# A change to a kernel

A Trainium2 kernel in raw Bass. Each change is traced through the code before it is run; then its result is given, and at the end why.

## The inputs

From the reference program:

~~~python
D_MODEL = 1024
BATCH = 1
SEQ = 256
DEPTH = 2
N_MIXERS = 2
N_MLSTM = (DEPTH + 1) // 2
N_HGRN = DEPTH // 2
CHUNK = 64
M_HEADS = 8
M_DV = D_MODEL // M_HEADS
M_DQK = M_DV // 2
M_QK = M_HEADS * M_DQK
M_V = M_HEADS * M_DV
M_PROJ = 2 * M_QK + 2 * M_V + 2 * M_HEADS
CONV_K = 4
IGATE_CAP = 15.0
HG_EXPAND = 128
HG_HEADS = D_MODEL // HG_EXPAND
HG_DK = HG_EXPAND
HG_DV = D_MODEL // HG_HEADS
HG_PROJ = 2 * HG_HEADS * HG_DK + 2 * D_MODEL
D_FF = 2816
N_EXPERTS = 8
TOP_K = 2
D_FF_EXPERT = D_FF // 2
EPS = 1e-6
NEG = -1e30
F_FLOOR = 1e-30
DEPTH_2 = 1
MEM_LEN = 256
MOBA_HEADS = 8
MOBA_HEAD_DIM = 64
MOBA_BLOCK = 256
MOBA_TOPK = 3
FOX_HEADS = 8
FOX_HEAD_DIM = 64
MEM_HEADS = 4
MEM_HEAD_DIM = 128
Q_BLOCK = 128
ROPE_THETA = 500000.0
ROPE_FRACTION_DIV = 4
N_BRANCHES = 3
D_FF_2 = ((-((-8 * D_MODEL) // 3)) + 255) // 256 * 256
NORM_EPS = 1e-6
MOBA_WIDTH = MOBA_HEADS * MOBA_HEAD_DIM
FOX_WIDTH = FOX_HEADS * FOX_HEAD_DIM
MEM_WIDTH = MEM_HEADS * MEM_HEAD_DIM
def setup_inputs(seed=0):
    out = dict(first_inputs(seed))
    for name, value in second_inputs(seed + 1).items():
        if name != "x":
            out[name + "_2"] = value
    return out
def setup_inputs(seed=0):
    import zlib
    import numpy as np
    out = dict(_drawn_inputs(seed))
    spreads = {}
    factors = {'norm1_w': 3.685,
     'norm2_w': 2.859,
     'm_i_bias': 8.0,
     'm_conv_b': 8.0,
     'm_norm_w': 6.537,
     'h_norm_w': 4.588,
     'g_q_moba_2': 4.199,
     'g_k_moba_2': 5.651,
     'g_q_fox_2': 4.697,
     'g_k_fox_2': 4.615,
     'g_q_mem_2': 8.0,
     'g_k_mem_2': 8.0,
     'g_mem_2': 5.847,
     'b_forget_2': 32.272}
    for name, (base, spread) in spreads.items():
        noise = np.random.default_rng([zlib.crc32(name.encode()), seed]).standard_normal(out[name].shape)
        drawn = base * np.exp(spread * noise) if base else spread * noise
        out[name] = jnp.asarray(drawn.astype(out[name].dtype))
    for name, factor in factors.items():
        out[name] = (out[name] * factor).astype(out[name].dtype)
    return out
~~~

## The kernel

This version passes the check below. Parts that the changes do not touch are left out, as marked.

~~~python
from contextlib import ExitStack
import numpy as np
import concourse.bass as bass
from concourse import mybir
SEQ, D = 256, 1024
KT = D // 128
TT = SEQ // 128
M_HEADS, M_DQK, M_DV = 8, 64, 128
M_QK, M_V = M_HEADS * M_DQK, M_HEADS * M_DV
H_HEADS, H_D = 8, 128
D_FF, N_EXPERTS = 2816, 8
D_GROUP = D_FF // 2
# ... lines 13 to 18 left out
N_RAW, N_HL = 3, 3
N_RAW_E = 6
UNIT = 2048
LEVELS = 7
V_NORM1, V_NORM2, V_C, V_CONVW, V_CONVB, V_MNORM, V_LB, V_HNORM, V_GMIX, V_GMEM, V_GFFN = \
    0, 16, 32, 40, 72, 80, 88, 96, 104, 112, 120
C_ID, C_CAUSAL, C_CAUSALT, C_COS, C_SIN, C_FOX, C_RANK, C_LEVEL = 0, 128, 256, 384, 400, 416, 434, 448
C_COLS = C_LEVEL + (LEVELS + 1) * 128
BRANCHES = ((0, A_HEADS, A_D, True, False), (A_HEADS, A_HEADS, A_D, True, True),
            (2 * A_HEADS, C_HEADS, C_D, False, False))
NORMED = ((0, 0, A_D, 0, 0, 0), (1, A_D, A_D, 0, 1, 1), (None, 4 * A_D + C_D, C_D, 2, 1, 2),
# ... lines 30 to 37 stand in the diff
E_TP = ((3, 6, 6), (14, 18, 18))
E_DOWN = ((7, 9), (19, 21))
E_BACK = ((8, 10), (20, 23))
# ... lines 41 to 52 left out
ATT_UNITS = (gate_units(0) + gate_units(1) + gate_units(2)
             + branch_units(0) + branch_units(1) + branch_units(2))
N_PAIRS = N_HEADS // 2
ATT_UNITS_IN = ((0, 1),) + tuple((u,) for u in range(2, 12))
ATT_INSIDE = 12
assert len(ATT_UNITS_IN) == N_PAIRS + 1 and len(ATT_UNITS) == ATT_INSIDE + 6
# ... lines 59 to 73 stand in the diff
    return 4 + h % 2
def t_bank_s(gh):
    return 2 * (gh % 2)
# ... lines 77 to 80 left out
          (9, 1): ((1, 2),), (10, 0): ((1, 3), (0, "o")), (10, 1): ((1, 4),), (11, 0): ((1, 5),), (11, 1): ((1, 6),),
          (12, 0): ((1, 7),), (12, 1): ((1, 8),), (13, 1): ((1, "o"),), (14, 1): ((0, "t"),), (16, 1): ((1, "t"),),
          (17, 1): ((1, "c"), (1, "g"))}
# ... lines 84 to 89 stand in the diff
    return 2 * ((PAIR_LEVELS + j % 2) % 4)
def h_step_bank(n):
    return 2 * ((PAIR_LEVELS + 2 + n % 2) % 4)
def shape_constants():
# ... lines 94 to 99 left out
    half = rot // 2
# ... lines 101 to 117 left out
def build(nc, t, out):
# ... lines 119 to 121 left out
    with ctx:
        ctx.enter_context(nc.allow_non_contiguous_dma(reason="small parameters"))
        def sb(name, shape, dt=fp):
            return ctx.enter_context(nc.sbuf_tensor(name, shape, dt))
        def sem(name):
            return ctx.enter_context(nc.semaphore(name))
# ... lines 128 to 131 left out
        AH = sb("AH", [128, KT, SEQ], fr)
        AL = sb("AL", [128, KT, SEQ], fr)
        HH = sb("HH", [128, 12, SEQ], fr)
        HL = sb("HL", [128, 12, SEQ], fr)
        acc = sb("acc", [128, 3, UNIT])
        GB = sb("GB", [128, 2, D])
        cst = sb("cst", [128, C_COLS])
        ones = sb("ones", [128, SEQ])
        identb = sb("identb", [128, 128], bf)
        maskb = sb("maskb", [128, 2, 128], bf)
        vec = sb("vec", [128, 128])
        adab = sb("adab", [128, 96])
        mod = sb("mod", [128, 4, KT])
        cond = sb("cond", [128, KT])
# ... lines 146 to 149 left out
        with ExitStack() as plain:
            AF = plain.enter_context(nc.sbuf_tensor("AF", [128, KT, SEQ], fp))
            TS = plain.enter_context(nc.sbuf_tensor("TS", [128, TT, D], fp))
            Z = plain.enter_context(nc.sbuf_tensor("Z", [128, 10240], fp))
# ... lines 154 to 158 left out
        ps = ctx.enter_context(nc.psum_tensor("ps", [128, 8, 512], fp))
# ... lines 160 to 178 left out
        raw_full = [sem(f"raw_full{i}") for i in range(N_RAW_E)]
        w_hi, w_lo = sem("w_hi"), sem("w_lo")
        w_used = sem("w_used")
        ada_used = sem("ada_used")
        ada_sum, gate_in, late_gate = sem("ada_sum"), sem("gate_in"), sem("late_gate")
        ps_free = sem("ps_free")
# ... lines 185 to 190 left out
        x_ready, x_part, tile_used, f_high = sem("x_ready"), sem("x_part"), sem("tile_used"), sem("f_high")
        sq_done = sem("sq_done")
        ts_ready, tp_done, a_ready = sem("ts_ready"), sem("tp_done"), sem("a_ready")
# ... lines 194 to 203 left out
        half_set, hn_half, mod_set = sem("half_set"), sem("hn_half"), sem("mod_set")
# ... lines 205 to 221 left out
        qk = Z[:, 0:2048].rearrange("p (k t) -> p k t", k=KT)
        vx = Z[:, 2048:2048 + TT * M_HEADS * 129].rearrange("p (i h e) -> p i h e", i=TT, h=M_HEADS)
        og = tok(Z[:, 4352:6400])
# ... lines 225 to 230 stand in the diff
        flatA = AF[:, :, :].rearrange("p k t -> p (k t)")
        flatT = TS[:, :, :].rearrange("p i n -> p (i n)")
        hq, hk, hb = acc[:, 0, :], acc[:, 1, :], acc[:, 2, :]
# ... lines 234 to 249 left out
        raw_at = [raw[:, i, :] for i in range(N_RAW)] + [acc[:, 0, :], acc[:, 2, :], Z[:, 2048:4096]]
# ... lines 251 to 262 left out
        ada_w = [t["ada_w"][l].rearrange("(k p) n -> k p n", p=128) for l in range(2)]
        m_in, m_out = wview(t["m_w_in"][0]), wview(t["m_w_out"][0])
# ... lines 265 to 271 left out
        class Walk:
# ... lines 273 to 278 left out
            def next_raw(self):
                s = self.slot
                self.slot = (s + 1) % self.depth
                self.uses[s] = self.uses[s] + 1
                return s, self.uses[s] * 16
# ... lines 284 to 287 left out
            def next_pair(self):
                p, b = self.pair, self.pb
                self.pair, self.pb = p + 1, (b + 1) % 4
                return p, 2 * b
# ... lines 292 to 302 left out
        E_COLS = [(512 * c, min(512, D_GROUP - 512 * c)) for c in range(3)]
        E_JOBS = [4 * E_COLS[j // 4][1] for j in range(12)] + JOBS[12:]
        LEAD = 2
        def at_least(eng, s, v):
            if not isinstance(v, int) or v > 0:
                eng.wait_ge(s, v)
        block = ctx.enter_context(nc.Block())
        @block.sync
        def _(sp):
            w = Walk()
            def load(w, src, n, view):
                slot, _ = w.next_raw()
                if slot in w.free_at:
                    s, v = w.free_at[slot]
                    sp.wait_ge(s, v)
                sp.dma_start(view(raw_at[slot][:, 0:n]), src).then_inc(raw_full[slot], 16)
                return slot
# ... lines 320 to 323 left out
            def m_unit(w, wm, k0, nk, c0, n=512):
                slot = load(w, wm[:, k0:k0 + nk, c0:c0 + n], nk * n, lambda r: r.rearrange("p (k n) -> p k n", k=nk))
                u, _ = w.next_unit()
                w.free_at[slot] = (w_lo, u + 1)
            def ada_unit(w, layer, chunk, k):
# ... lines 329 to 334 stand in the diff
                        m_unit(w, wm, k0, 4, c0 + 512 * c)
            def group(w, wg, wu, wd, side=lambda j: None):
                for c, (c0, n) in enumerate(COLS):
                    t_unit(w, wg, c0, n)
                    side(2 * c)
                    t_unit(w, wu, c0, n)
                    side(2 * c + 1)
                for c in range(2):
                    for n, (k0, nk) in enumerate(KS):
                        m_unit(w, wd, k0, nk, 512 * c)
                        side(12 + 3 * c + n)
            def expert(w, e, j0, j1, later=0):
# ... lines 347 to 349 left out
                units = [(wm, k0, 4, c0, n) for c0, n in E_COLS for wm in (wg, wu) for k0 in (0, 4)]
# ... lines 351 to 353 left out
            def half(w, names, e, side=lambda j: None):
                g, u, d = (t[n][0] for n in names)
                cut = slice(e * D_GROUP, (e + 1) * D_GROUP) if isinstance(e, int) else bass.ds(e * D_GROUP, D_GROUP)
                group(w, wview(g[:, cut]), wview(u[:, cut]), wview(d[cut, :]), side)
            for k in range(KT):
# ... lines 359 to 377 stand in the diff
            for u, unit in enumerate(units):
                unit()
                if u in H_ADA:
                    ada_unit(w, 1, 2, H_ADA.index(u))
# ... lines 382 to 396 left out
            sp.wait_ge(*w.free_at[N_RAW])
# ... lines 398 to 413 left out
            for i in range(TT):
                sp.wait_ge(out_ready, i + 2)
                sp.dma_start(out_rows[:, i, 512:D], X[:, i, 512:D]).then_inc(out_done, 16)
# ... lines 417 to 425 left out
        def _(act):
            steps = [0]
            def link(ins):
                steps[0] += 1
                ins.then_inc(act_step, 1)
                act.wait_ge(act_step, steps[0])
            act.dma_start(cst[:, C_ID:C_ID + 128], t["shape_consts"][:, C_ID:C_ID + 128]).then_inc(cst_in, 16)
# ... lines 433 to 443 left out
            act.activation(cond[:, :], vec[:, V_C:V_C + 8], ACT.Silu).then_inc(cond_set, 1)
            act.dma_start(cst[:, C_ID + 128:], t["shape_consts"][:, C_ID + 128:]).then_inc(cst_in, 16)
            def hi(w, n=UNIT):
                s, full = w.next_raw()
                u, h = w.next_unit()
                act.wait_ge(raw_full[s], full)
                at_least(act, w_used, u - N_HL + 1)
                act.activation(whi[:, h, 0:n], raw_at[s][:, 0:n], ACT.Copy).then_inc(w_hi, 1)
# ... lines 452 to 454 left out
            def skip_raw(w, n):
                for _ in range(n):
                    w.next_raw()
            roots = [0]
            def root(n, c0=0):
                roots[0] += 1
                act.wait_ge(root_in, roots[0])
                act.activation(rs[:, c0:c0 + n], rs[:, c0:c0 + n], ACT.Sqrt).then_inc(root_out, 1)
            halves_set = [0]
            def second_half(scale, shift=None, split=True):
# ... lines 465 to 468 left out
                for k in range(4):
                    src = ps[:, bank + k // 2, SEQ * (k % 2):SEQ * (k % 2) + SEQ]
                    if shift is None:
                        ins = act.activation(AF[:, 4 + k, :], src, ACT.Identity, scale=scale[:, 4 + k:5 + k])
                    else:
                        ins = act.activation(AF[:, 4 + k, :], src, ACT.Identity, bias=shift[:, 4 + k:5 + k],
                                             scale=scale[:, 4 + k:5 + k])
                if split:
# ... lines 477 to 486 stand in the diff
                        kk = 4 * q + k
                        act.activation(AH[:, kk, :], ps[:, bank + k // 2, SEQ * (k % 2):SEQ * (k % 2) + SEQ], ACT.Identity,
                                       scale=scale if isinstance(scale, float) else scale[:, kk:kk + 1]).then_inc(f_high, 1)
            def squares(src):
# ... lines 491 to 494 left out
            def first_squares(n):
                act.wait_ge(x_part, 3 * n + 1)
# ... lines 497 to 499 left out
            def second_squares(n):
                for i in range(TT):
                    act.wait_ge(x_part, 3 * n + 2 + i)
# ... lines 503 to 505 left out
            def group(w, side=lambda j: None, begin=0):
                first_unit, first_pb, done = w.unit - begin, w.pb, w.hidden
                def silu(c):
                    act.wait_ge(w_used, first_unit + 2 * c + 2)
                    at_least(act, hid_done, done + c - 1)
                    n, bank = 2 * COLS[c][1], 2 * ((first_pb + c) % 4)
                    act.activation(sil[:, c % 2, 0:n], ps[:, bank, 0:n], ACT.Silu).then_inc(silu_done, 1)
                for j in range(begin, 18):
                    hi(w, JOBS[j])
                    side(j)
                    if 3 <= j <= 13 and j % 2:
                        silu((j - 3) // 2)
                w.hidden = done + 6
                for _ in range(8):
                    w.next_pair()
# ... lines 521 to 528 left out
            def expert(v, e, tiles):
                first = v.unit - LEAD
                banks = [2 * ((v.pb + i) % 4) for i in range(E_PAIRS)]
                def silu(c):
                    act.wait_ge(w_used, first + 4 * c + 2)
# ... lines 534 to 630 left out
            def take(order):
                for kind in order:
                    if kind == "a":
                        skip_raw(w, 1)
                    else:
                        hi(w)
# ... lines 637 to 643 left out
            act.activation(rows[:, 3, :], rows[:, 3, :], ACT.Ln, bias=1.0).then_inc(g_act, 1)
            take(M_BEFORE[5:7])
            act.wait_ge(g_vec, 2)
            act.activation(rows[:, 7, :], rows[:, 7, :], ACT.Exp, scale=-1.0).then_inc(g_act, 1)
            take(M_BEFORE[7:9])
            for q in range(2):
                act.wait_ge(conv_done, q + 1)
                act.activation(qk[:, 4 * q:4 * q + 4, :], qk[:, 4 * q:4 * q + 4, :], ACT.Silu).then_inc(qk_silu, 1)
                take(M_BEFORE[9 + 2 * q:11 + 2 * q])
            def values_out(c):
# ... lines 654 to 660 left out
                act.sem_inc(ps_free, 1)
# ... lines 662 to 664 left out
            def output_gate(c):
                act.wait_ge(w_used, 10 + 2 * c)
                act.activation(og[:, :, 512 * c:512 * c + 512], ps[:, 6:8, :], ACT.Tanh, scale=0.5).then_inc(ogs_set, 1)
                act.wait_ge(ogs_set, c + 1)
                act.sem_inc(ps_free, 1)
# ... lines 670 to 679 left out
            for slot in range(M_HEADS + 1):
                if slot in (3, 7):
                    output_gate(slot // 4)
                if slot < M_HEADS:
# ... lines 684 to 688 left out
                    act.activation(em[:, h % 2, 256:384], ps[:, bank, 256:384], ACT.Exp, bias=gcol[:, 1, h:h + 1],
                                   scale=-1.0).then_inc(m_exp, 1)
                if slot == M_HEADS - 1:
                    root(8)
# ... lines 693 to 718 stand in the diff
            group(w, skip_ada, LEAD)
            act.wait_ge(h_vec, 1)
            act.activation(lbc[:, 0:8], lbc[:, 0:8], ACT.Exp).then_inc(h_act, 1)
# ... lines 722 to 725 left out
            act.dma_start(GB[:, 1, :], t["ada_b"][1:2, 5 * D:6 * D].to_broadcast([128, D])).then_inc(late_gate, 16)
# ... lines 727 to 735 left out
            def forget_out(c):
                src = h_unit_pair(2 * c)
                cut = slice(1024 * c, 1024 * c + 1024)
                if c == 0:
                    act.wait_ge(l_mm, H_STEPS.index((0, "c")) + 1)
                act.activation(flatA[:, cut].rearrange("p (b n) -> p b n", b=2), src, ACT.Sigmoid)
                act.activation(hk[:, cut].rearrange("p (b n) -> p b n", b=2), src, ACT.Sigmoid, scale=-1.0).then_inc(u_free, 1)
                act.wait_ge(u_free, 2 * c + 1)
                act.wait_ge(h_vec, 2)
                for k in range(4 * c, 4 * c + 4):
                    one = slice(SEQ * k, SEQ * k + SEQ)
                    ins = act.activation(flatA[:, one], flatA[:, one], ACT.Identity, bias=lbc[:, k:k + 1],
                                         scale=lbc[:, 8 + k:9 + k])
# ... lines 749 to 752 left out
            def query_out(c):
                src = h_unit_pair(2 * c + 1)
                act.activation(hq[:, 1024 * c:1024 * c + 1024].rearrange("p (b n) -> p b n", b=2), src, ACT.Silu)\
                   .then_inc(u_free, 1)
            def value_out(c):
                src = h_unit_pair(4 + c)
                act.activation(hv[:, :, 512 * c:512 * c + 512], src, ACT.Copy).then_inc(u_free, 1)
            def gate_out(c):
                src = h_unit_pair(6 + c)
                act.activation(og[:, :, 512 * c:512 * c + 512], src, ACT.Silu).then_inc(u_free, 1)
# ... lines 763 to 926 left out
        def _(pe):
            w = Walk()
            stage = [0]
            def pair(w):
                p, bank = w.next_pair()
                at_least(pe, ps_free, p - 3)
                return bank
# ... lines 934 to 956 left out
            def m_unit(w, bank, k0, nk, kts, sh=AH, sl=AL, s0=0, n=512, tiles=TT, t0=0, between=lambda: None,
                       by_tile=False):
                u, h = w.next_unit()
                if sh is AH:
                    input_half(k0 // 4)
                pe.wait_ge(w_lo, u + 1)
                wh = whi[:, h, 0:nk * n].rearrange("p (k n) -> p k n", k=nk)
                wl = wlo[:, h, 0:nk * n].rearrange("p (k n) -> p k n", k=nk)
                for i in range(tiles):
                    for k in range(nk):
                        kk = k0 + k
                        cut = slice(128 * (t0 + i), 128 * (t0 + i + 1))
                        ins = three(ps[:, bank + i, 0:n], sh[:, s0 + kk, cut], sl[:, s0 + kk, cut], wh[:, k, :], wl[:, k, :],
                                    kk == 0, kk == kts - 1)
                    if i == 0:
                        between()
                        if by_tile:
                            ins.then_inc(tile_used, 1)
                ins.then_inc(w_used, 1)
            def m_matrix(w, chunks, by_tile=False):
                for c in range(chunks):
                    bank = pair(w)
                    for k0 in (0, 4):
                        m_unit(w, bank, k0, 4, KT, by_tile=by_tile and c == chunks - 1 and k0 == 4)
            def keep_busy(w, n, bank=None):
                if bank is None:
                    at_least(pe, ps_free, w.pair - 3)
                    bank = 2 * w.pb
                for _ in range(n):
                    pe.matmul(ps[:, bank, 0:SEQ], ident, ones[:, :], start=True, stop=True)
            def transposes(w, before=0):
                stage[0] += 1
                keep_busy(w, before)
                for q in range(2):
                    pe.wait_ge(ts_ready, 2 * stage[0] - 1 + q)
# ... lines 992 to 1002 left out
            def ada_cols(bank, c0, sums, n0, n):
                for f in range(n):
                    ins = pe.matmul(ps[:, bank, c0 + f:c0 + f + 1], sums[:, n0 + 128 * f:n0 + 128 * (f + 1)],
                                    ones[:, 0:1], start=True, stop=True)
                return ins
            def ada_rows(bank, sums, n0):
                for c in range(2):
# ... lines 1010 to 1029 stand in the diff
                        if c == 0:
                            pe.wait_ge(hid_done, done + min(6, (k0 + nk + 1) // 2))
                        m_unit(w, bank, k0, nk, FT, HH, HL, by_tile=c == 1 and k0 == KS[-1][0])
                w.hidden = done + 6
# ... lines 1034 to 1043 left out
            def expert(w, e, tiles):
                def hidden_tp(bank, c):
                    pe.wait_ge(e_prod, 3 * e + c + 1)
                    for b in range(E_COLS[c][1] // 128):
                        for j in range(tiles):
                            c0 = SEQ * (b % 2) + 128 * j
# ... lines 1050 to 1154 left out
            pe.transpose(ps[:, bank + 1, 0:96], TS[0:96, 1, 128:256], cst[0:96, C_ID:C_ID + 96]).then_inc(rows_t, 1)
# ... lines 1156 to 1158 left out
            pe.wait_ge(ada_used, 6)
            keep_busy(w, 8)
            pe.wait_ge(ada_used, 8)
            ada_cols(ada_bank, 0, acc[:, 0, :], 0, 16).then_inc(ada_sum, 1)
# ... lines 1163 to 1178 left out
            for r, row in ((0, 5), (1, 7)):
                for i in range(TT):
                    ins = pe.transpose(ps[:, bank, 16 * r + 8 * i:16 * r + 8 * i + 8], rows[:, row, 128 * i:128 * (i + 1)],
                                       cst[0:8, C_ID:C_ID + 8])
            ins.then_inc(col_tp, 1)
            m_matrix(w, 1)
            def m_scores(h):
# ... lines 1186 to 1200 stand in the diff
                at_least(pe, head_out, h - 1)
                pe.wait_ge(m_pt, h + 1)
                p = pt[:, h % 2, :]
# ... lines 1204 to 1207 left out
            def m_gate_half(n):
                c, k0, i = n // 4, 4 * (n // 2 % 2), n % 2
                if i == 0:
                    if k0 == 0:
                        p, _ = w.next_pair()
                        if c:
                            pe.wait_ge(ps_free, p)
# ... lines 1215 to 1230 left out
            for slot in range(M_HEADS + 1):
# ... lines 1232 to 1237 left out
                if slot == M_HEADS - 1:
                    p, _ = w.next_pair()
                    pe.wait_ge(ps_free, p)
                    pe.wait_ge(ada_used, 16)
                    ada_rows(6, acc[:, 1, :], 0).then_inc(ada_sum, 1)
                if slot >= 1:
# ... lines 1244 to 1273 stand in the diff
            transposes(w, 16)
            keep_busy(w, 4)
# ... lines 1276 to 1278 left out
            def level_product(c, s):
# ... lines 1280 to 1285 left out
                else:
                    pe.wait_ge(l_kq, H_UPDATES.index((c, s)) + 1)
# ... lines 1288 to 1295 left out
            def value_product(c):
                n, last = H_STEPS.index((c, "o")), H_STEPS.index((c, 8))
                bank = h_step_bank(n)
                pe.wait_ge(l_free[n % 2], n // 2)
                pe.wait_ge(l_free[last % 2], last // 2 + 1)
                pe.wait_ge(l_free[(last + 1) % 2], (last + 1) // 2)
# ... lines 1302 to 1319 left out
            def gate_sums(c):
# ... lines 1321 to 1323 left out
                sums, n0 = ((acc[:, 1, :], 0), (late_sums, 1024))[c]
# ... lines 1325 to 1552 left out
        def _(dve):
# ... lines 1554 to 1556 left out
            def link(ins):
                steps[0] = steps[0] + 1
                ins.then_inc(vec_step, 1)
                dve.wait_ge(vec_step, steps[0])
# ... lines 1561 to 1563 left out
            def free(w, ins):
                w.next_pair()
                ins.then_inc(ps_free, 1)
                dve.wait_ge(ps_free, w.pair)
            def bank_of(w):
                return 2 * w.pb
            def lo(w, n=UNIT):
                s, _ = w.next_raw()
                u, h = w.next_unit()
                dve.wait_ge(w_hi, u + 1)
                dve.tensor_tensor(wlo[:, h, 0:n], raw_at[s][:, 0:n], whi[:, h, 0:n].bitcast(fp), ALU.subtract)\
                   .then_inc(w_lo, 1)
            def los(w, k):
                for _ in range(k):
                    lo(w)
            def ada_unit(w, sums, k):
                s, full = w.next_raw()
                at_least(dve, ada_used, w.ada)
                dve.wait_ge(raw_full[s], full)
                if k == 0:
                    ins = dve.tensor_scalar(sums, raw_at[s], cond[:, 0:1], None, ALU.mult)
                else:
# ... lines 1586 to 1591 stand in the diff
                    link(dve.tensor_scalar(m, ss[:, c0:c0 + n], 1.0 / width, EPS, ALU.mult, ALU.add))
                else:
                    link(dve.scalar_tensor_tensor(m, ss[:, 2:4], 1.0 / width, first, ALU.mult, ALU.add))
                dve.reciprocal(y, m).then_inc(root_in, 1)
                counts["root"] += 1
                dve.wait_ge(root_out, counts["root"])
# ... lines 1598 to 1601 left out
            counts = dict(half=0, set=0, high=0, root=0, sq=0, ts=0, tp=0, a=0)
            def normalise(src, by_parts=False):
                counts["sq"] += 2
                dve.wait_ge(sq_done, counts["sq"])
                if by_parts:
                    first = nt[:, 2:4]
                    link(dve.tensor_scalar(first, ss[:, 0:2], 1.0 / D, EPS, ALU.mult, ALU.add))
                    counts["sq"] += 2
                    dve.wait_ge(sq_done, counts["sq"])
# ... lines 1611 to 1613 left out
                for q in range(2):
                    for i in range(TT):
                        cut = slice(512 * q, 512 * q + 512)
# ... lines 1617 to 1624 stand in the diff
                        kk = 4 * q + k
                        dve.wait_ge(f_high, counts["high"] + 2 * (k // 2) + 2)
                        ins = dve.scalar_tensor_tensor(AL[:, kk, :], ps[:, bank + k // 2, SEQ * (k % 2):SEQ * (k % 2) + SEQ],
                                                       scale if isinstance(scale, float) else scale[:, kk:kk + 1],
                                                       AH[:, kk, :].bitcast(fp), ALU.mult, ALU.subtract)
                    counts["high"] += 4
                    ins.then_inc(a_ready, 1)
                    counts["a"] += 1
# ... lines 1633 to 1640 stand in the diff
                    if q:
                        counts["half"] += 1
                        counts["set"] += 1
                        dve.wait_ge(half_set, counts["set"])
                        assert w.pair == FEATURE_PAIRS[counts["half"] - 1]
                        w.next_pair()
                        dve.sem_inc(ps_free, 1)
# ... lines 1648 to 1652 left out
                    dve.wait_ge(tp_done, counts["tp"])
                    bank = bank_of(w)
                    for k in range(4):
                        kk = 4 * q + k
                        src = ps[:, bank + k // 2, SEQ * (k % 2):SEQ * (k % 2) + SEQ]
# ... lines 1658 to 1673 left out
                dve.wait_ge(a_ready, counts["a"])
            def norm_scale(scale_cols, norm_cols):
                link(dve.scalar_tensor_tensor(scl, scale_cols, 1.0, norm_cols, ALU.add, ALU.mult))
            def residual(w, c, used, gate=None, tile=None, s=None):
# ... lines 1678 to 1709 left out
                dve.sem_inc(ps_free, 1)
            def out_matrix(w, ahead, tile, units=(2, 4), ready=0):
                first = w.unit - LEAD - ready
                los(w, 2 - ready)
                residual(w, 0, first + units[0], GB[:, 0, :], s=x_part)
                ahead()
                residual(w, 1, first + units[1], GB[:, 0, :], tile, x_part)
            def columns(w, m0, layer, f0):
                bank = bank_of(w)
                free(w, dve.tensor_tensor(mod[:, m0:m0 + 2, :], ps[:, bank, 0:16].rearrange("p (a k) -> p a k", a=2),
                                          adab[:, 48 * layer + f0:48 * layer + f0 + 16].rearrange("p (a k) -> p a k", a=2),
                                          ALU.add))
# ... lines 1722 to 1735 stand in the diff
                n = 2 * COLS[c][1]
                free(w, dve.tensor_tensor(hid[:, c % 2, 0:n], sil[:, c % 2, 0:n], ps[:, bank + 1, 0:n], ALU.mult))
                hh = HH[:, 2 * c:2 * c + n // SEQ, :].rearrange("p k t -> p (k t)")
                hl = HL[:, 2 * c:2 * c + n // SEQ, :].rearrange("p k t -> p (k t)")
                link(dve.tensor_copy(hh, hid[:, c % 2, 0:n]))
# ... lines 1741 to 1758 stand in the diff
                            side(1, j)
                        evac_d(w, unit, 1, gate, None, None)
                        between()
                    else:
                        if not last:
                            los(w, LEAD)
                        evac_d(w, unit, 1, gate, tiles, s)
                w.hidden = done + 12
                return w
# ... lines 1768 to 1773 left out
            dve.tensor_copy(vec[:, :], ps[:, 0, 0:128]).then_inc(vec_set, 1)
# ... lines 1775 to 1783 left out
            dve.tensor_copy(identb[:, :], ident)
            dve.tensor_copy(maskb[:, :, :], cst[:, C_CAUSAL:C_CAUSAL + 256].rearrange("p (a n) -> p a n", a=2))\
# ... lines 1786 to 1793 stand in the diff
            dve.wait_ge(ada_sum, 1)
            columns(w, 0, 0, 0)
            norm_scale(mod[:, 1, :], vec[:, V_NORM1:V_NORM1 + 8])
# ... lines 1797 to 1805 left out
            dve.scalar_tensor_tensor(rows[:, 2, :], rows[:, 1, :], -1.0, rows[:, 1, :], ALU.mult, ALU.max).then_inc(g_vec, 1)
            take(M_BEFORE[4:6])
            dve.wait_ge(g_act, 1)
            link(dve.scalar_tensor_tensor(rows[:, 4, :], rows[:, 1, :], 0.0, rows[:, 3, :], ALU.min, ALU.subtract))
# ... lines 1810 to 1815 stand in the diff
                dve.wait_ge(w_used, 2 * q + 2)
                bank = bank_of(w)
# ... lines 1818 to 1840 left out
            dve.sem_inc(ps_free, 1)
# ... lines 1842 to 1863 left out
            def norm_heads(c):
                counts["sq"] += 1
                dve.wait_ge(sq_done, counts["sq"])
# ... lines 1867 to 1873 left out
            for slot in range(M_HEADS + 1):
# ... lines 1875 to 1880 left out
                if slot == M_HEADS - 1:
                    norm_heads(0).then_inc(hn_half, 1)
                take(M_SLOTS[slot])
            w.next_pair(), w.next_pair()
            dve.wait_ge(ada_sum, 2)
            dve.wait_ge(gate_in, 32)
# ... lines 1887 to 1907 stand in the diff
            dve.tensor_tensor(lbc[:, 0:8], vec[:, V_LB:V_LB + 8], vec[:, V_LB:V_LB + 8], ALU.subtract)\
               .then_inc(h_vec, 1)
            def first_columns():
# ... lines 1911 to 1917 stand in the diff
            link(dve.reciprocal(lbc[:, 8:16], lbc[:, 0:8]))
            link(dve.tensor_tensor(lbc[:, 0:8], lbc[:, 0:8], lbc[:, 8:16], ALU.mult))
            link(dve.tensor_tensor(lbc[:, 0:8], lbc[:, 0:8], lbc[:, 0:8], ALU.subtract))
            both(dve.tensor_scalar(lbc[:, 8:16], lbc[:, 0:8], -1.0, 1.0, ALU.mult, ALU.add), h_vec, 2)
            def decays(c):
                dve.wait_ge(f_set, c + 1)
                link(dve.tensor_scalar(h_decay(0, c), h_decay(0, c), F_FLOOR, None, ALU.max))
                for j in range(6):
                    two = h_decay(j, c).rearrange("p (n two) -> p n two", two=2)
                    link(dve.tensor_tensor(h_decay(j + 1, c), two[:, :, 0], two[:, :, 1], ALU.mult))
            def level_update(c, s):
# ... lines 1929 to 1949 left out
                dve.tensor_tensor(right, right, over_left.to_broadcast([128, n, b]), ALU.mult).then_inc(l_kq, 1)
            def level_mask(c, s):
# ... lines 1952 to 1957 left out
                c0 = C_LEVEL + 128 * (LEVELS - s)
# ... lines 1959 to 2157 left out
            def expert(v, e, tiles):
                first = v.unit - LEAD
                def product(c):
                    dve.wait_ge(e_silu, 3 * e + c + 1)
                    dve.wait_ge(w_used, first + 4 * c + 4)
                    _, _ = v.next_pair()
# ... lines 2164 to 2513 left out
~~~

## The check

Each version is built for the chip and then run in the instruction-level simulator with its race detector on. The run must end, and the outputs must be finite and agree with the reference within bounds. A version can fail by a data race, a semaphore race, a deadlock, NaN or inf, wrong values, a read of memory that it has not written, or a refusal by the build. The simulator fills memory that was never written with NaN and refuses most reads of bytes that still belong to an earlier tile.

## Change 1, to the kernel above

~~~diff
--- before.py
+++ after.py
@@ -30,8 +30,8 @@
           (3, 2 * A_D, A_D, 1, 0, 3), (4, 3 * A_D, A_D, 1, 1, 4), (6, 4 * A_D, C_D, 2, 0, 6))
 NORM_BEHIND = {entry[5]: n for n, entry in enumerate(NORMED)}
 PAIR_HEADS = 2 + 2 + 1 + 2 + 2 + 1 + 2 + 1
-PAIR_FFN = PAIR_HEADS + 2 + 2 + 2 + 2
-PAIR_LEVELS = PAIR_FFN + 16 + 1 + 2
+PAIR_FFN = PAIR_HEADS + 2 + 1 + 2 + 2
+PAIR_LEVELS = PAIR_FFN + 16 + 2 + 2
 PAIR_MOE = PAIR_LEVELS + 2 + 2 + 1 + 2 + 1 + 2
 E_PAIRS = 16
 E_GU = ((1, 2, 5), (12, 13, 16))
@@ -59,15 +59,14 @@
 def att_bank(u):
     return 6 if u < ATT_INSIDE else (0, 2, 6)[(u - ATT_INSIDE) % 3]
 FEATURE_TPS = (2, 4, 6, 8, 10, 12, 14, 22, 24)
-FEATURE_PAIRS = (3, PAIR_HEADS + 1, PAIR_FFN - 1, PAIR_FFN + 16 + 1 + 1,
+FEATURE_PAIRS = (3, PAIR_HEADS + 1, PAIR_FFN - 1, PAIR_LEVELS - 1,
                  PAIR_MOE - 7, PAIR_MOE + E_PAIRS * N_EXPERTS + 1, PAIR_MOE + E_PAIRS * N_EXPERTS + 2 + 2 + 1,
                  PAIR_FFN2 - 5, PAIR_FFN2 - 1)
 M_BEFORE = "wwaawwwwwwawawaa"
-M_SLOTS = ("a", "aw", "aw", "a", "aw", "a", "aw", "", "")
-M_AFTER = "aaa"
+M_SLOTS = ("a", "aw", "a", "aw", "a", "aw", "w", "", "")
 M_HALVES = ((0, 1), (2,), (3,), (4,), (5,), (6,), (7,), ())
-M_STREAM = M_BEFORE + "".join(M_SLOTS) + M_AFTER
-assert M_STREAM.count("a") == 16 and M_STREAM.count("w") == 14
+M_STREAM = M_BEFORE + "".join(M_SLOTS)
+assert M_STREAM.count("a") == 12 and M_STREAM.count("w") == 14
 def m_bank_s(h):
     return 2 * (h % 2)
 def m_bank_o(h):
@@ -84,6 +83,7 @@
 H_STEPS = tuple(step for at in sorted(H_PLAN) for step in H_PLAN[at])
 H_ADA = (2, 3, 4, 5, 9, 10, 13, 15)
 FFN_ADA = (0, 2, 4, 6, 8, 12, 14, 16)
+GATE_ADA = (3, 5, 7, 9)
 H_UPDATES = tuple(step for step in H_STEPS if step[1] in range(1, 9))
 assert len(H_ADA) == len(FFN_ADA) == 8
 def h_unit_bank(j):
@@ -225,6 +225,7 @@
         em = Z[:, 6400:7168].rearrange("p (b n) -> p b n", b=2)
         pt = Z[:, 7168:7936].rearrange("p (b n) -> p b n", b=2)
         rows = Z[0:8, 7936:7936 + 8 * SEQ].rearrange("p (r t) -> p r t", r=8)
+        high_row = Z[64:72, 7936 + 6 * SEQ:7936 + 7 * SEQ]
         hv = tok(Z[:, 2048:4096])
         at = Z[:, 6400:8448].rearrange("p (g n) -> p g n", g=16)
         ax = Z[:, 8448:9472].rearrange("p (h n) -> p h n", h=H_HEADS)
@@ -329,6 +330,11 @@
                 slot = load(w, ada_w[layer][k, :, chunk * UNIT:(chunk + 1) * UNIT], UNIT, lambda r: r)
                 w.ada += 1
                 w.free_at[slot] = (ada_used, w.ada)
+            def ada_two(w, layer, c0, m):
+                src = ada_w[layer][2 * m:2 * m + 2, :, c0:c0 + D].rearrange("k p n -> p k n")
+                slot = load(w, src, UNIT, lambda r: r.rearrange("p (k n) -> p k n", k=2))
+                w.ada += 1
+                w.free_at[slot] = (ada_used, w.ada)
             def m_matrix(w, wm, c0, chunks, kts=KT):
                 for c in range(chunks):
                     for k0 in range(0, kts, 4):
@@ -359,19 +365,25 @@
                 ada_unit(w, 0, 0, k)
             units = [lambda c=c: t_unit(w, m_in, 256 * c, 256) for c in range(4)]
             units += [lambda m=m: m_unit(w, m_in, 4 * (m % 2), 4, 2 * M_QK + 512 * (m // 2)) for m in range(8)]
-            units += [lambda m=m: m_unit(w, m_out, 4 * (m % 2), 4, 512 * (m // 2)) for m in range(4)]
+            units += [lambda m=m: m_unit(w, m_out, 4 * (m // 2), 4, 512 * (m % 2)) for m in range(4)]
             taken = 0
             for kind in M_STREAM:
-                if kind == "a":
-                    ada_unit(w, 0, w.ada // 8, w.ada % 8)
+                if kind == "a" and w.ada < 16:
+                    ada_unit(w, 0, 1, w.ada - 8)
+                elif kind == "a":
+                    ada_two(w, 0, 4 * D, w.ada - 16)
                 else:
                     units[taken]()
                     taken += 1
             for unit in units[taken:]:
                 unit()
+            def ffn_ada(e, j):
+                if j in FFN_ADA:
+                    ada_unit(w, 1, e, FFN_ADA.index(j))
+                if e == 0 and j in GATE_ADA:
+                    ada_two(w, 0, 5 * D, GATE_ADA.index(j))
             for e in range(2):
-                half(w, ("ffn_w_gate", "ffn_w_up", "ffn_w_down"), e,
-                     lambda j: ada_unit(w, 1, e, FFN_ADA.index(j)) if j in FFN_ADA else None)
+                half(w, ("ffn_w_gate", "ffn_w_up", "ffn_w_down"), e, lambda j: ffn_ada(e, j))
             units = [lambda c=c: t_unit(w, h_in, 256 * c, 256) for c in (4, 5, 0, 1, 6, 7, 2, 3)]
             units += [lambda m=m: m_unit(w, h_in, 4 * (m % 2), 4, 2 * D + 512 * (m // 2)) for m in range(8)]
             units += [lambda m=m: m_unit(w, h_out, 4 * (m // 2), 4, 512 * (m % 2)) for m in range(4)]
@@ -477,10 +489,10 @@
                     link(ins)
                     ins = act.activation(AH[:, 4:8, :], AF[:, 4:8, :], ACT.Copy)
                 ins.then_inc(half_set, 1)
-            def features_high(scale):
+            def features_high(scale, qs=(0, 1)):
                 n = halves_set[0]
-                halves_set[0] += 1
-                for q in range(2):
+                halves_set[0] += qs[-1]
+                for q in qs:
                     act.wait_ge(tp_done, FEATURE_TPS[n] - 1 + q)
                     bank = 2 * ((FEATURE_PAIRS[n] - 1 + q) % 4)
                     for k in range(4):
@@ -693,26 +705,30 @@
                 take(M_SLOTS[slot])
                 if slot >= 3:
                     squares_of(slot - 3)
-            take(M_AFTER)
             squares_of(M_HEADS - 2)
+            features_high(vec[:, V_MNORM:V_MNORM + 8], (0,))
             squares_of(M_HEADS - 1)
             root(8, 8)
-            features_high(vec[:, V_MNORM:V_MNORM + 8])
             his(w, 2)
+            features_high(vec[:, V_MNORM:V_MNORM + 8], (1,))
             def skip_ada(j):
                 if j in FFN_ADA:
                     skip_raw(w, 1)
+            def skip_first(j):
+                skip_ada(j)
+                if j in GATE_ADA:
+                    skip_raw(w, 1)
             for j in range(LEAD):
                 hi(w)
-                skip_ada(j)
+                skip_first(j)
                 if j == 0:
                     first_squares(0)
             second_squares(0)
             second_half(scl, mod[:, 2, :])
             act.dma_start(GB[:, 0, :], t["ada_b"][1:2, 2 * D:3 * D].to_broadcast([128, D])).then_inc(gate_in, 16)
             w.pair, w.pb = PAIR_FFN, PAIR_FFN % 4
-            group(w, skip_ada, LEAD)
-            w.next_pair()
+            group(w, skip_first, LEAD)
+            w.next_pair(), w.next_pair()
             for j in range(LEAD):
                 hi(w)
                 skip_ada(j)
@@ -1010,20 +1026,13 @@
                     ins = pe.matmul(ps[:, bank + c, :], ones[:, 0:128], sums[:, n0 + 512 * c:n0 + 512 * (c + 1)],
                                     start=True, stop=True)
                 return ins
-            def ada_gates(w, which):
-                for g in which:
-                    bank = pair(w)
-                    if g == 1:
-                        ada_cols(bank, 0, acc[:, 1, :], 1024, 8)
-                        ada_cols(bank, 8, acc[:, 2, :], 0, 8).then_inc(ada_sum, 1)
-                    else:
-                        ada_rows(bank, acc[:, 1 + g // 2, :], 512 * g).then_inc(ada_sum, 1)
-            def group(w):
+            def group(w, between=lambda: None):
                 done = w.hidden
                 for c, (_, n) in enumerate(COLS):
                     bank = pair(w)
                     t_unit(w, bank, n)
                     t_unit(w, bank + 1, n)
+                between()
                 for c in range(2):
                     bank = pair(w)
                     for k0, nk in KS:
@@ -1186,15 +1195,16 @@
                 bank = m_bank_s(h)
                 at_least(pe, m_pt, h - 1)
                 ro, kt = 64 * (h % 2), h // 2
-                pick = cst[0:8, C_ID + h:C_ID + h + 1].to_broadcast([8, 128])
-                M = rows[:, 6, :]
+                r0 = 64 - ro
+                pick = cst[r0:r0 + 8, C_ID + r0 + h:C_ID + r0 + h + 1].to_broadcast([8, 128])
+                M = high_row if r0 else rows[:, 6, :]
+                q, k = qk[ro:ro + 64, kt, :], qk[ro:ro + 64, 4 + kt, :]
                 pe.matmul(ps[:, bank, 0:256], pick, M, start=True, stop=False)
+                pe.matmul(ps[:, bank + 1, 0:256], k[:, 0:128], q, start=True, stop=True)
                 pe.matmul(ps[:, bank, 0:128], identb[:, :], maskb[:, 1, :], start=False, stop=True)
                 pe.matmul(ps[:, bank, 256:384], pick, M[:, 128:256], start=True, stop=False)
-                pe.matmul(ps[:, bank, 256:384], identb[:, :], maskb[:, 1, :], start=False, stop=True)
-                q, k = qk[ro:ro + 64, kt, :], qk[ro:ro + 64, 4 + kt, :]
-                pe.matmul(ps[:, bank + 1, 0:256], k[:, 0:128], q, start=True, stop=True)
-                pe.matmul(ps[:, bank + 1, 256:384], k[:, 128:256], q[:, 128:256], start=True, stop=True)\
+                pe.matmul(ps[:, bank + 1, 256:384], k[:, 128:256], q[:, 128:256], start=True, stop=True)
+                pe.matmul(ps[:, bank, 256:384], identb[:, :], maskb[:, 1, :], start=False, stop=True)\
                   .then_inc(m_sc, 1)
             def m_values(h):
                 bank = m_bank_o(h)
@@ -1244,30 +1254,37 @@
                     m_values(slot - 1)
             assert w.pair == PAIR_HEADS
             stage[0] += 1
-            for q in range(2):
-                bank = pair(w)
-                if q:
-                    keep_busy(w, 6, 0)
-                    pe.wait_ge(ts_ready, 2 * stage[0])
-                else:
-                    pe.wait_ge(hn_half, 1)
+            head_banks = pair(w), pair(w)
+            sum_bank = pair(w)
+            out_banks = pair(w), pair(w)
+            def normed_half(q):
+                bank = head_banks[q]
                 for k in range(4):
                     for i in range(TT):
                         ins = pe.transpose(ps[:, bank + k // 2, SEQ * (k % 2) + 128 * i:SEQ * (k % 2) + 128 * (i + 1)],
                                            TS[:, i, 512 * q + 128 * k:512 * q + 128 * (k + 1)], ident)
                 ins.then_inc(tp_done, 1)
-            pe.wait_ge(ps_free, PAIR_HEADS)
-            keep_busy(w, 5)
+            pe.wait_ge(hn_half, 1)
+            normed_half(0)
+            keep_busy(w, 7, out_banks[0])
             new_input()
-            m_matrix(w, 1)
-            pe.wait_ge(ada_used, 24)
-            ada_gates(w, (1, 2))
-            m_matrix(w, 1, by_tile=True)
+            m_unit(w, out_banks[0], 0, 4, KT)
+            m_unit(w, out_banks[1], 0, 4, KT)
+            pe.wait_ge(ts_ready, 2 * stage[0])
+            normed_half(1)
+            pe.wait_ge(ada_used, 20)
+            ada_cols(sum_bank, 0, acc[:, 1, :], 1024, 8)
+            ada_cols(sum_bank, 8, acc[:, 2, :], 0, 8).then_inc(ada_sum, 1)
+            m_unit(w, out_banks[0], 4, 4, KT)
+            m_unit(w, out_banks[1], 4, 4, KT, by_tile=True)
             transposes(w, 12)
             keep_busy(w, 4)
             new_input()
             assert w.pair == PAIR_FFN
-            group(w)
+            def second_gate():
+                pe.wait_ge(ada_used, 29)
+                ada_rows(pair(w), acc[:, 2, :], 1024).then_inc(ada_sum, 1)
+            group(w, second_gate)
             pe.wait_ge(ada_used, 32)
             ada_cols(pair(w), 0, acc[:, 0, :], 0, 16).then_inc(ada_sum, 1)
             group(w)
@@ -1586,6 +1603,18 @@
                     ins = dve.scalar_tensor_tensor(sums, raw_at[s], cond[:, k:k + 1], sums, ALU.mult, ALU.add)
                 ins.then_inc(ada_used, 1)
                 w.ada += 1
+            def ada_two(w, sums, m):
+                s, full = w.next_raw()
+                at_least(dve, ada_used, w.ada)
+                dve.wait_ge(raw_full[s], full)
+                two = raw_at[s].rearrange("p (k n) -> p k n", k=2)
+                if m == 0:
+                    link(dve.tensor_scalar(sums, two[:, 0, :], cond[:, 0:1], None, ALU.mult))
+                else:
+                    link(dve.scalar_tensor_tensor(sums, two[:, 0, :], cond[:, 2 * m:2 * m + 1], sums, ALU.mult, ALU.add))
+                dve.scalar_tensor_tensor(sums, two[:, 1, :], cond[:, 2 * m + 1:2 * m + 2], sums, ALU.mult, ALU.add)\
+                   .then_inc(ada_used, 1)
+                w.ada += 1
             def root(n, width, c0=0, first=None):
                 m, y, s = ms[:, c0:c0 + n], rs[:, c0:c0 + n], nt[:, c0:c0 + n]
                 if first is None:
@@ -1617,8 +1646,8 @@
                         ins = dve.tensor_scalar(TS[:, i, cut], src[:, i, cut], rs[:, i:i + 1], None, ALU.mult)
                     ins.then_inc(ts_ready, 1)
                 counts["ts"] += 2
-            def features_low(w, scale):
-                for q in range(2):
+            def features_low(w, scale, qs=(0, 1)):
+                for q in qs:
                     counts["tp"] += 1
                     bank = bank_of(w)
                     for k in range(4):
@@ -1633,8 +1662,9 @@
                     dve.wait_ge(a_ready, counts["a"])
                     w.next_pair()
                     dve.sem_inc(ps_free, 1)
-                assert w.pair == FEATURE_PAIRS[counts["half"]] + 1
-                counts["half"] += 1
+                if qs[-1]:
+                    assert w.pair == FEATURE_PAIRS[counts["half"]] + 1
+                    counts["half"] += 1
             def to_features(w, scale, shift=None, split=True):
                 for q in range(2):
                     counts["tp"] += 1
@@ -1722,14 +1752,6 @@
             def gate_rows(which, bank):
                 return dve.tensor_tensor(GB[:, which, :].rearrange("p (b n) -> p b n", b=2), ps[:, bank:bank + 2, :],
                                          GB[:, which, :].rearrange("p (b n) -> p b n", b=2), ALU.add)
-            def ada_gates(w, n, layer, which):
-                for g in which:
-                    dve.wait_ge(ada_sum, n + g)
-                    if g == 1:
-                        columns(w, 2, layer, 24)
-                        continue
-                    dve.wait_ge(gate_in, 32 * (layer + 1))
-                    free(w, gate_rows(g // 2, bank_of(w)))
             def evac_t(w, c, done):
                 dve.wait_ge(silu_done, done + c + 1)
                 bank = bank_of(w)
@@ -1741,18 +1763,22 @@
                 dve.tensor_tensor(hl, hid[:, c % 2, 0:n], hh.bitcast(fp), ALU.subtract).then_inc(hid_done, 1)
             def evac_d(w, first_unit, c, gate, tile, s):
                 residual(w, c, first_unit + 12 + 3 * (c + 1), gate, tile if c else None, s)
-            def group_from(w, first, first_unit, done, side, gate, tile, s):
+            def group_from(w, first, first_unit, done, side, gate, tile, s, hidden_out):
                 for j in range(first, 18):
                     lo(w, JOBS[j])
                     side(j)
                     if 3 <= j <= 13 and j % 2:
                         evac_t(w, (j - 3) // 2, done)
+                    if j == 13:
+                        hidden_out()
                 evac_d(w, first_unit, 0, gate, tile, s)
-            def groups(w, gate, tiles, s, side=lambda e, j: None, last=False, between=lambda: None):
+            def groups(w, gate, tiles, s, side=lambda e, j: None, last=False, between=lambda: None,
+                       hidden_out=lambda: None):
                 first_unit, done = w.unit - LEAD, w.hidden
                 for e in range(2):
                     unit = first_unit + 18 * e
-                    group_from(w, 2, unit, done + 6 * e, lambda j: side(e, j), gate, None, (None, s)[e])
+                    group_from(w, 2, unit, done + 6 * e, lambda j: side(e, j), gate, None, (None, s)[e],
+                               (hidden_out, lambda: None)[e])
                     if e == 0:
                         for j in range(2):
                             lo(w, JOBS[j])
@@ -1786,8 +1812,10 @@
                .then_inc(consts_set, 1)
             def take(order):
                 for kind in order:
-                    if kind == "a":
-                        ada_unit(w, acc[:, w.ada // 8, :], w.ada % 8)
+                    if kind == "a" and w.ada < 16:
+                        ada_unit(w, acc[:, 1, :], w.ada - 8)
+                    elif kind == "a":
+                        ada_two(w, acc[:, 2, 0:D], w.ada - 16)
                     else:
                         lo(w)
             take(M_BEFORE[0:1])
@@ -1810,6 +1838,7 @@
             link(dve.tensor_tensor_scan(rows[:, 2, :], ones[0:8, :], rows[:, 4, :], 0.0, ALU.mult, ALU.add))
             link(dve.scalar_tensor_tensor(rows[:, 5, :], rows[:, 0, :], 15.0, rows[:, 2, :], ALU.mult, ALU.subtract))
             link(dve.tensor_tensor_scan(rows[:, 6, :], ones[0:8, :], rows[:, 5, :], 0.0, ALU.mult, ALU.max))
+            dve.tensor_copy(high_row, rows[:, 6, :])
             dve.tensor_tensor(rows[:, 7, :], rows[:, 2, :], rows[:, 6, :], ALU.add).then_inc(g_vec, 1)
             take(M_BEFORE[6:7])
             def convolve(q):
@@ -1887,21 +1916,24 @@
             free(w, gate_rows(0, 6))
             m_divide(M_HEADS - 1)
             dve.sem_inc(heads_done, 1)
+            features_low(w, vec[:, V_MNORM:V_MNORM + 8], (0,))
             gate_heads(1)
             counts["ts"] += 2
             norm_heads(1).then_inc(ts_ready, 2)
-            features_low(w, vec[:, V_MNORM:V_MNORM + 8])
-            take(M_AFTER)
+            los(w, 2)
+            features_low(w, vec[:, V_MNORM:V_MNORM + 8], (1,))
             def ffn_ada(e, j):
                 if j in FFN_ADA:
                     ada_unit(w, acc[:, e, :], FFN_ADA.index(j))
+                if e == 0 and j in GATE_ADA:
+                    ada_two(w, acc[:, 2, D:2 * D], GATE_ADA.index(j))
+            dve.wait_ge(ada_sum, 3)
+            columns(w, 2, 0, 24)
             def ffn_start():
-                ada_gates(w, 2, 0, (1, 2))
-                lo(w)
-                ffn_ada(0, 0)
-                lo(w)
-                ffn_ada(0, 1)
-            out_matrix(w, ffn_start, 1)
+                for j in range(LEAD):
+                    lo(w)
+                    ffn_ada(0, j)
+            out_matrix(w, ffn_start, 1, units=(3, 4), ready=2)
             norm_scale(mod[:, 3, :], vec[:, V_NORM2:V_NORM2 + 8])
             normalise(X, True)
             to_features(w, scl, mod[:, 2, :])
@@ -1911,7 +1943,10 @@
                 dve.wait_ge(ada_sum, 5)
                 columns(w, 0, 1, 0)
                 norm_scale(mod[:, 1, :], vec[:, V_NORM1 + 8:V_NORM1 + 16])
-            w = groups(w, GB[:, 1, :], 3, x_part, side=ffn_ada, between=first_columns)
+            def second_gate():
+                dve.wait_ge(ada_sum, 4)
+                free(w, gate_rows(1, bank_of(w)))
+            w = groups(w, GB[:, 1, :], 3, x_part, side=ffn_ada, between=first_columns, hidden_out=second_gate)
             normalise(X, True)
             to_features(w, scl, mod[:, 0, :])
             dve.wait_ge(h_act, 1)
~~~

### Trace

1. Diff, hunk by hunk.
   - Constants: `PAIR_FFN` and `PAIR_LEVELS` are re-summed, `FEATURE_PAIRS[3]` is reworded, `M_SLOTS` changes, `M_AFTER` goes, `GATE_ADA` arrives.
   - `high_row`: a view of Z partitions 64 to 71, columns 9472 to 9727.
   - SP: `ada_two` loads two k rows of 1024 columns into one slot; the `m_out` unit order changes; `ffn_ada` is added.
   - ACT: `features_high(scale, qs)` is split in halves, the first ahead of `root(8, 8)` and the second behind `his(w, 2)`; `skip_first` is added; one more `next_pair` follows the first group.
   - PE: `ada_gates` is removed; `group(between)` is added; `m_scores` is reordered and uses `high_row`; the head tail takes five pairs up front; `second_gate` is added.
   - DVE: `ada_two`, `features_low(qs)`, a `hidden_out` hook, `take`, the `high_row` copy, the new tail, and `second_gate`.

2. Pair counts. `PAIR_HEADS` = 2+2+1+2+2+1+2+1 = 13. `PAIR_FFN` = 13+2+1+2+2 = 20 (was 21). `PAIR_LEVELS` = 20+16+2+2 = 40 (was 21+16+1+2 = 40), so everything later is unmoved. `FEATURE_PAIRS` gives 14 for the head half, 19 for the `transposes(w, 12)` after the heads and 39 for the next. On the PE, heads end at 13, then 2+1+2+2 reaches 20, and 8+1+1+8+2 reaches 40. The totals agree.

3. Stream counts. `M_BEFORE` holds 6 "a" and 10 "w"; the new `M_SLOTS` hold 6 "a" and 4 "w". That is 12 and 14, as asserted. Adding the eight first loads, `w.ada` reaches 20: units 8 to 15 use `ada_unit`, and 16 to 19 use `ada_two` with m = 0 to 3, covering k 0 to 7. The PE's `pe.wait_ge(ada_used, 20)` matches.

4. Gate loads in the first FFN half. Through j = 9 there are five FFN units (0, 2, 4, 6, 8) and four gate units (3, 5, 7, 9), so `ada_used` reaches 29, which is what the PE's `second_gate` waits for. With j = 12, 14, 16 it reaches 32, the next wait. On the DVE, `ffn_start` covers j = 0 and 1 and `group_from` starts at 2, so none is skipped. This count closes.

5. `high_row`. Does the PE read it after it is written? `dve.tensor_copy(high_row, rows[:, 6, :])` follows a linked scan that wrote row 6, and the next DVE instruction, which writes row 7, carries `g_vec`. The Trainium skill's PSUM page calls VectorE's queue strict FIFO, and `identb` before `maskb` uses the same form of signalling. ACT waits `g_vec` 2 before its `Exp` on row 7, and increments `g_act`. The PE's wait before transposing row 7 is in left-out lines. The 8 partitions start at 64 and the input at 0, with a single input, so the copy raises no two-input quadrant question.

6. `m_scores`. For even h, `ro` = 0 and `r0` = 64: `pick` is cst rows 64 to 71 at column 64+h of the identity, whose single one lies at row 64+h. For odd h it is rows 0 to 7. Both operands share partitions each time. Could different row tiles meet in one bank? The pick matmul writes `bank`, while the neighbouring q·k matmul on the other row half writes `bank + 1`. The full-height `identb` matmul follows in `bank`. The `start=True` at column 256 clears bits of `bank` only after the 0 to 255 group has stopped. Closed.

7. The head tail on the PE. The lines are `head_banks = pair(w), pair(w)`, `sum_bank = pair(w)`, `out_banks = pair(w), pair(w)`, and only then `normed_half(0)`. `pair` runs `at_least(pe, ps_free, p - 3)` at the call, so the waits enter the PE's stream in that place. By hand from `w.pair` = 13:
   - p = 13: waits 10, bank 2.
   - p = 14: waits 11, bank 4.
   - p = 15: waits 12, bank 6.
   - p = 16: waits 13, bank 0.
   - p = 17: waits 14, bank 2.

   The fifth wait is for pair 13 to be released, the very pair that `normed_half(0)` is still to fill; both have bank 2.

8. Can `ps_free` reach 14 some other way? The slot-7 code takes p = 12 and waits `ps_free` 12, meaning pairs 0 to 11 are released. DVE's `free(w, gate_rows(0, 6))` then releases pair 12, and `free` itself waits for `ps_free` to reach `w.pair` = 13. That DVE count follows from the assertion in `features_low`, where 15 after two halves leaves 13 before them. The old PE line `pe.wait_ge(ps_free, PAIR_HEADS)` also puts 13 as the count once the head banks are out.

   The next DVE increment is the `dve.sem_inc(ps_free, 1)` inside `features_low(w, ..., (0,))`. `m_divide` and `heads_done` stand before it, and the printed increment there goes to `heads_done`. Some of `m_divide`'s body is left out, but a surplus release there would contradict the pair accounting.

9. What does that increment depend on? In `features_low`, DVE waits `f_high`, which ACT raises in `features_high(..., (0,))`. ACT first waits `tp_done` at `FEATURE_TPS[1] - 1 + 0` = 3. The third `tp_done` increment is `ins.then_inc(tp_done, 1)` in `normed_half(0)`; the earlier two belong to the first transposes. `normed_half(0)` is behind the PE's wait for 14.

   The cycle is therefore: PE waits for DVE, DVE for ACT, and ACT for PE. ACT's `his(w, 2)` and DVE's `los(w, 2)` come after these blocked lines and cannot break it. Before the change, pairs 13 and 14 were taken one at a time with transposes between, and p = 17 came after both halves had been issued.

10. Remaining places, briefly. `sum_bank` (6) is freed by `columns(w, 2, 0, 24)` at DVE pair 15, in the PE's order. The `m_out` order k0 = 0 for both chunks and then k0 = 4 matches the four PE `m_unit` calls. With `ready=2`, `units=(3, 4)` counts those four units for the two residuals. None of these is reached if step 9 holds.

11. Weighing. The stream and pair totals agree, and the new `high_row` operand is legal. The wait for 14 in `out_banks` precedes the only instructions that can lead to the fourteenth release, on every schedule. The forecast is a hang at that wait.

Verdict before the run: it deadlocks (chance of passing: 4 in 100).

### Result

The version deadlocked.

~~~text
DeadlockException: Deadlock detected!
simulate(): machine quiescent with 19 timeline(s) still parked — deadlock:
  core 0 I-124: parked on SemWait { wait: SyncWait { sync_type: semaphore, id: 107, ant_name: Some("w_lo"), wait_mode: sem_ge_imm, wait_value: Some(15), wait_reg: None }, receive_overhead_ns: 0 }
  core 0 I-2779: parked on SemWait { wait: SyncWait { sync_type: semaphore, id: 113, ant_name: Some("ps_free"), wait_mode: sem_ge_imm, wait_value: Some(14), wait_reg: None }, receive_overhead_ns: 12 }
  core 0 I-680: parked on SemWait { wait: SyncWait { sync_type: semaphore, id: 156, ant_name: Some("l_mm"), wait_mode: sem_ge_imm, wait_value: Some(26), wait_reg: None }, receive_overhead_ns: 35 }
  core 0 I-867: parked on SemWait { wait: SyncWait { sync_type: semaphore, id: 135, ant_name: Some("tp_done"), wait_mode: sem_ge_imm, wait_value: Some(3), wait_reg: None }, receive_overhead_ns: 8 }
[cut]
~~~

## Trying a fix

Steps 7 to 9 found it: `ps_free` 14 is the PE's wait for p = 17, and `tp_done` 3 is ACT's wait for `normed_half(0)`. The message is cut before any `f_high` line. The second output pair must be taken after that half; the first may stay ahead of `keep_busy`.

~~~diff
--- before.py
+++ after.py
@@ -1257,5 +1257,4 @@
             head_banks = pair(w), pair(w)
             sum_bank = pair(w)
-            out_banks = pair(w), pair(w)
             def normed_half(q):
                 bank = head_banks[q]
@@ -1267,5 +1266,7 @@
             pe.wait_ge(hn_half, 1)
             normed_half(0)
+            out_banks = [pair(w)]
             keep_busy(w, 7, out_banks[0])
+            out_banks.append(pair(w))
             new_input()
             m_unit(w, out_banks[0], 0, 4, KT)
~~~

Pairs keep the numbers 13 to 17 and their banks. Pair 16 waits for 13, which `gate_rows` supplies; pair 17 waits for 14 after `normed_half(0)`, so ACT and DVE can release bank 2 before `out_banks[1]` reuses it. Units 12 and 13 then let `his(w, 2)` proceed. The later counts, `ada_sum` 3 to 5 and `ada_used` 20 and 29, close as printed. A hazard in left-out lines, hidden so far by the hang, is the remaining risk. Chance of passing: 85 in 100.

The patched version passed the check.

The pass shows that the wait for 14 behind `normed_half(0)` ends the hang, so the patch cures the fault; the patched version was not run on a chip. The change's other hunks passed with it, none tested alone. The first `m_unit` writes only `out_banks[0]`, yet it still stands behind the wait for pair 13's release. Against "Units 12 and 13": by `u - N_HL + 1`, unit 15 needs `w_used` 13, so unit 12 suffices.

## Why change 1 failed

The rule comes from the code: a wait stands in the engine's stream where `pair` is called, not where its bank is first written. Before the change pair 17 was taken after the transposes of both halves, so the transposes that lead to the release it needs stood ahead of its wait. Taking the two head pairs early is not the fault: the patched version still does so. A chip would likely hang too (not run): the Trainium skill's page on debugging hangs lists unsatisfiable semaphore waits as a cause of hangs.

The trace in hindsight. The forecast before the first run was right, and steps 7 to 9 decided it.

Step 8 leaned on the left-out body of `m_divide`, and step 5 left the PE's wait before reading `high_row` in left-out lines. The hang settles step 8, since the wait for 14 was never met. It does not reach step 10, but the patched version keeps that `sum_bank` and unit order and passes.

To carry over. When bank reservations that carry a wait are gathered ahead of the work, number each wait and check that the release it needs does not depend on an instruction queued behind it on the same engine.
